# A change to a kernel

A Trainium2 kernel in raw Bass. Each change is traced through the code before it is run; then its result is given, and at the end why.

## The inputs

From the reference program:

~~~python
D_MODEL = 1024
BATCH = 1
SEQ = 512
DEPTH = 1
HEAD_DIM = 64
SB_HEADS = 8
SB_WIDTH = SB_HEADS * HEAD_DIM
RW_HEADS = 8
RW_WIDTH = RW_HEADS * HEAD_DIM
DECAY_LORA = 64
ICLR_LORA = 64
GATE_LORA = 160
N_BRANCHES = 2
SHIFT_WIDTH = 3 * RW_WIDTH + DECAY_LORA + ICLR_LORA + GATE_LORA
IN_COLS = 3 * SB_WIDTH + SHIFT_WIDTH + N_BRANCHES * D_MODEL
N_GROUPS = 4
EXPERTS_PER_GROUP = 8
N_EXPERTS = N_GROUPS * EXPERTS_PER_GROUP
TOP_K_IN_GROUP = 2
D_EXPERT = 512
Q_BLOCK = 128
NORM_EPS = 1e-6
GN_EPS = 64e-5
L2_EPS = 1e-12
kernel_name = 'hybrid_stickbreak_rwkv7_hmoe_block'
_drawn_inputs = setup_inputs
def setup_inputs(seed: int = 0) -> dict:
    key = jax.random.key(seed)
    ks = jax.random.split(key, 32)
    f32 = jnp.float32
    L = DEPTH
    def nrm(k, shape, scale):
        return jax.random.normal(k, shape, f32) * scale
    return {
        'x': nrm(ks[0], (BATCH, SEQ, D_MODEL), 1.0),
        'c': nrm(ks[1], (BATCH, D_MODEL), 1.0),
        'w_mod': nrm(ks[2], (L, D_MODEL, 6 * D_MODEL), 0.5 * D_MODEL ** -0.5),
        'b_mod': nrm(ks[3], (L, 6 * D_MODEL), 0.01),
        'norm_gains': 1.0 + nrm(ks[4], (L, 4, D_MODEL), 0.02),
        'w_in': nrm(ks[5], (L, D_MODEL, IN_COLS), D_MODEL ** -0.5),
        'gate_bias': nrm(ks[6], (L, N_BRANCHES * D_MODEL), 0.01),
        'shift_mu': jax.random.uniform(ks[7], (L, SHIFT_WIDTH), f32),
        'w0': nrm(ks[8], (L, RW_WIDTH), 0.5),
        'w_decay_up': nrm(ks[9], (L, DECAY_LORA, RW_WIDTH), 0.5 * DECAY_LORA ** -0.5),
        'a0': nrm(ks[10], (L, RW_WIDTH), 0.1),
        'w_iclr_up': nrm(ks[11], (L, ICLR_LORA, RW_WIDTH), ICLR_LORA ** -0.5),
        'w_gate_up': nrm(ks[12], (L, GATE_LORA, RW_WIDTH), GATE_LORA ** -0.5),
        'k_k': 0.85 + nrm(ks[13], (L, RW_WIDTH), 0.05),
        'k_a': 1.0 + nrm(ks[14], (L, RW_WIDTH), 0.05),
        'r_k': nrm(ks[15], (L, RW_HEADS, HEAD_DIM), 0.1),
        'lnx_w': 1.0 + nrm(ks[16], (L, RW_WIDTH), 0.02),
        'lnx_b': nrm(ks[17], (L, RW_WIDTH), 0.01),
        'w_o_sb': nrm(ks[18], (L, SB_WIDTH, D_MODEL), SB_WIDTH ** -0.5),
        'w_o_rw': nrm(ks[19], (L, RW_WIDTH, D_MODEL), RW_WIDTH ** -0.5),
        'w_out': nrm(ks[20], (L, D_MODEL, D_MODEL), D_MODEL ** -0.5),
        'w_group': nrm(ks[21], (L, D_MODEL, N_GROUPS), D_MODEL ** -0.5),
        'w_router': nrm(ks[22], (L, D_MODEL, N_EXPERTS), D_MODEL ** -0.5),
        'w_up1': nrm(ks[23], (L, N_EXPERTS, D_MODEL, D_EXPERT), D_MODEL ** -0.5),
        'w_up3': nrm(ks[24], (L, N_EXPERTS, D_MODEL, D_EXPERT), D_MODEL ** -0.5),
        'w_down': nrm(ks[25], (L, N_EXPERTS, D_EXPERT, D_MODEL), D_EXPERT ** -0.5),
    }
def setup_inputs(seed=0):
    import zlib
    import numpy as np
    out = dict(_drawn_inputs(seed))
    spreads = {}
    factors = {'gate_bias': 7.372, 'k_k': 4.407, 'lnx_w': 3.122, 'lnx_b': 8.0}
    for name, (base, spread) in spreads.items():
        noise = np.random.default_rng([zlib.crc32(name.encode()), seed]).standard_normal(out[name].shape)
        drawn = base * np.exp(spread * noise) if base else spread * noise
        out[name] = __import__('jax').numpy.asarray(drawn.astype(out[name].dtype))
    for name, factor in factors.items():
        out[name] = (out[name] * factor).astype(out[name].dtype)
    return out
~~~

## The kernel

This version passes the check below. Parts that the changes do not touch are left out, as marked.

~~~python
from contextlib import ExitStack
import numpy as np
import concourse.bass as bass
from concourse import mybir
F32 = mybir.dt.float32
F32R = mybir.dt.float32r
I32 = mybir.dt.int32
ALU = mybir.AluOpType
ACT = mybir.ActivationFunctionType
AX = mybir.AxisListType.X
P = 128
T = 512
D = 1024
KD = D // P
NT = T // P
# ... lines 16 to 21 left out
E = 32
EG = 8
NG = 4
CAP = 64
NSET = 3
LOOPED = 30
MAXO = 18
LAST = LOOPED + MAXO
MAXB = LAST + E - LOOPED
# ... lines 31 to 62 left out
def constants():
# ... lines 64 to 84 left out
    put("iota64", np.broadcast_to(c, (P, 64)))
    put("m64", np.broadcast_to(CAP * np.arange(8)[None, :], (P, 8)))
    put("blk18", np.broadcast_to(LOOPED + np.arange(MAXO)[None, :], (P, MAXO)))
    put("dest", np.concatenate([p + P * np.arange(4)[None, :] + T * ch - NOWHERE for ch in range(2)], 1))
    put("slot", p % CAP + CAP * np.array([[0, 1, 2, LAST, LAST + 1]]))
    put("eps", np.broadcast_to(np.array([[1e-6, 64e-5, 1.0, 0.0]]), (P, 4)))
    return m
def build(nc, x, c, w_mod, b_mod, gains, w_in, gate_bias, shift_mu, w0, w_decay_up, a0, w_iclr_up, w_gate_up,
# ... lines 93 to 95 left out
    with ctx:
# ... lines 97 to 105 left out
        with (nc.sbuf_tensor("results", [P, D], F32R) as yo, nc.sbuf_tensor("key_rows", [P, 2, T], F32) as key_rows,
              nc.sbuf_tensor("key_diagonals", [P, 2, NT, P], F32) as key_diag):
            pass
        h_lo_first = sb("h_lower_first", [P, 6, T], F32R)
        with (nc.sbuf_tensor("w_upper", [P, 3, KD, P], F32R) as w_hi, nc.sbuf_tensor("h_lower_last", [P, 2, T], F32R) as h_lo_last,
              nc.sbuf_tensor("w_lower1", [P, 4096], F32R) as w_lo1, nc.sbuf_tensor("w_lower2", [P, 4096], F32R) as w_lo2,
              nc.sbuf_tensor("between0", [P, 6 * 2048], F32), nc.sbuf_tensor("wo1_lower", [P, KD, T], F32R) as wo1_lower,
              nc.sbuf_tensor("between1", [P, 7 * 2048], F32), nc.sbuf_tensor("h_upper", [P, KD, T], F32R) as h_hi):
            pass
        with nc.sbuf_tensor("m_lower", [P, KD, T], F32R) as m_lower:
            pass
        with (nc.sbuf_tensor("over0", [P, 4096], F32), nc.sbuf_tensor("wo0_lower", [P, KD, 512], F32R) as wo0_lower,
              nc.sbuf_tensor("over1", [P, 4096 + 1024], F32), nc.sbuf_tensor("m_upper0", [P, 6, 512], F32R) as m_upper0,
              nc.sbuf_tensor("over2", [P, 7 * 2048], F32), nc.sbuf_tensor("wo0_upper0", [P, 4, 512], F32R) as wo0_upper0,
              nc.sbuf_tensor("over3", [P, 2048], F32), nc.sbuf_tensor("wo0_upper1", [P, 4, 512], F32R) as wo0_upper1,
              nc.sbuf_tensor("over4", [P, 2048], F32), nc.sbuf_tensor("m_upper1", [P, 2, 512], F32R) as m_upper1,
              nc.sbuf_tensor("over5", [P, 3072], F32), nc.sbuf_tensor("wo1_upper", [P, KD, 512], F32R) as wo1_upper):
            pass
        with (nc.sbuf_tensor("on0", [P, 3 * 4096 + 2 * 2048], F32), nc.sbuf_tensor("orw_upper0", [P, 2, D], F32R) as orw_upper0,
              nc.sbuf_tensor("on1", [P, 5 * 2048], F32), nc.sbuf_tensor("orw_upper1", [P, 2, D], F32R) as orw_upper1,
              nc.sbuf_tensor("on2", [P, 2048], F32), nc.sbuf_tensor("y_lower", [P, FT, T], F32R) as y_lo,
              nc.sbuf_tensor("on3", [P, 3 * 2048], F32), nc.sbuf_tensor("orw_lower1", [P, 2, D], F32R) as orw_lower1):
            pass
        ring = sb("ring", [P, 3, 4096])
        with nc.sbuf_tensor("below", [P, 10 * 2048], F32), nc.sbuf_tensor("sp_parts", [P, 4, ZW], F32R) as sp_parts:
            pass
        with nc.sbuf_tensor("under_back", [P, 12 * 2048 + 512], F32), nc.sbuf_tensor("back", [P, NSET, T], F32R) as back:
# ... lines 133 to 145 left out
        idx_i = sb("idx_i", [CAP, MAXB], I32)
        idx_now = sb("idx_now", [CAP, NSET], I32)
        nblk_i = sb("nblk_i", [1, 24], I32)
        ps = ctx.enter_context(nc.psum_tensor("ps", [P, 8, 512], F32))
# ... lines 150 to 153 left out
        def V(name, i=None, n=1):
            a, w = PAR[name]
            return par[:, a:a + w] if i is None else par[:, a + i:a + i + n]
# ... lines 157 to 205 left out
        gates_rw = ring[:, 2, :].rearrange("p (k t) -> p k t", k=KD)
        gated = S(5, 1)[:, 0:1024].rearrange("p (b n) -> p b n", b=2)
        eset_up = [(ring[:, 0, :], ring[:, 1, :]), (S(8, 2), S(10, 2)), (S(0, 2), S(15, 2))]
        eset_down = [(ring[:, 2, 0:2048], ring[:, 2, 2048:4096]), (S(6, 1), S(7, 1)), (S(2, 1), S(5, 1))]
        hrow = [S(14, 1)[0:CAP, 0:D], S(14, 1)[0:CAP, D:2 * D], S(13, 1)[0:CAP, D:2 * D]]
        hgT = S(12, 1)[:, 0:512].rearrange("p (k s) -> p k s", k=KD)
        sil, hid, hidT = (S(13, 1)[:, 256 * i:256 * i + 256] for i in range(3))
        acc = x1
        x1_rows = [S(i)[:, 0:D] for i in (0, 1, 15, 16)]
        route2 = ST[:, :, :].rearrange("p b n -> p (b n)")
# ... lines 216 to 221 stand in the diff
            q, o = k // 4, 512 * (k % 4)
            first, step = ((8, 2), (0, 15))[u - 1]
            return arena[:, first + q:first + q + step + 1:step, o:o + 512]
        row_out = raw[:, :, :].rearrange("p a n -> p (a n)")[:, 0:D]
        rsc = S(12, 1)
        selb = S(13, 1)[:, 0:2 * NT * MAXB].rearrange("p (c t b) -> p c t b", c=2, t=NT)
        ovb = S(13, 1)[:, 400:400 + MAXO * E].rearrange("p (m e) -> p m e", e=E)
        def rview(a, n, t):
            return rsc[:, a:a + n].rearrange("p (t n) -> p t n", t=t)
        fin_sq = S(2)[:, 0:D]
# ... lines 232 to 273 left out
        h2_moved, table_ready = sem("h2_moved"), sem("table_ready")
        logit_done, gsum_ready, oh_ready, rank_done, factor_ready, table_done, route_ready = (sem(n) for n in (
            "logit_done", "gsum_ready", "oh_ready", "rank_done", "factor_ready", "table_done", "route_ready"))
# ... lines 277 to 279 left out
        w_now_ready, back_step = sem("w_now_ready"), sem("back_step")
        back_done, back_added, yo_upper, x1_back = (sem(n) for n in (
            "back_done", "back_added", "yo_upper", "x1_back"))
# ... lines 283 to 286 left out
        BACK_BANK, FIN_BANK = (4, 6, 4, 6), (4, 6, 0, 2)
        fin_ss, fin_sum, fin_row, fin_rstd, first_ready, fin_ready = (sem(n) for n in (
            "fin_ss", "fin_sum", "fin_row", "fin_rstd", "first_ready", "fin_ready"))
# ... lines 290 to 318 left out
        before = {}
        for n, sl in enumerate(slot_of):
            shared = {1: (1, 3, 4), 3: (1, 3), 4: (1, 4)}.get(sl, (sl,))
            before[n] = max([i for i in range(n) if slot_of[i] in shared], default=None)
# ... lines 323 to 388 left out
        def _(sp):
# ... lines 390 to 427 left out
            first = lambda i, m: esrc[i][:, bass.ds(2, 1), 2048 * m:2048 * m + 2048].rearrange("p a n -> p (a n)")
            first_down = dn[:, bass.ds(2, 1), :, :].rearrange("p a k n -> p (a k) n")
            sp.wait_ge(x1_ready, 2 * NT)
            for m in range(2):
                sp.dma_start(eset_up[2][0][:, 2048 * m:2048 * m + 2048], first(0, m)).then_inc(w_in_sem[2][m], 16)
            sp.dma_start(eset_down[2][0], first_down[:, 0, :]).then_inc(w_in_sem[2][2], 16)
            sp.wait_ge(logit_done, NT)
            sp.wait_ge(h2_moved, 16 * NT)
            sp.wait_ge(hrow_in[0], 16)
            for m in range(2):
                sp.dma_start(eset_up[2][1][:, 2048 * m:2048 * m + 2048], first(1, m)).then_inc(w_in_sem[2][m], 16)
            sp.dma_start(eset_down[2][1], first_down[:, 1, :]).then_inc(w_in_sem[2][2], 16)
            with sp.Fori(0, LOOPED // NSET - 1) as it:
                for u in range(NSET):
                    sp.wait_ge(up_half, NSET * it + (u + 1))
                    load_expert(sp, u, 0, NSET * it + (NSET + u))
                    sp.wait_ge(up_done, NSET * it + (u + 1))
                    load_expert(sp, u, 1, NSET * it + (NSET + u))
                    sp.wait_ge(down_done, NSET * it + (u + 1))
                    load_expert(sp, u, 2, NSET * it + (NSET + u))
            sp.wait_ge(route_ready, 1)
            n_over = sp.value_load(nblk_i[0:1, 1:2], min_val=0, max_val=MAXO // NSET)
            with sp.If(n_over > 0):
                with sp.Fori(0, n_over) as it:
                    for u in range(NSET):
                        e = sp.value_load(nblk_i[0:1, bass.ds(NSET * it + 2 + u, 1)], min_val=0, max_val=E - 1)
                        sp.wait_ge(up_half, NSET * it + (LOOPED + u + 1 - NSET))
                        load_expert(sp, u, 0, e)
                        sp.wait_ge(up_done, NSET * it + (LOOPED + u + 1 - NSET))
                        load_expert(sp, u, 1, e)
                        sp.wait_ge(down_done, NSET * it + (LOOPED + u + 1 - NSET))
# ... lines 459 to 462 left out
            again = sp.value_load(nblk_i[0:1, 20:21], min_val=LOOPED // NSET - 1, max_val=(LOOPED + MAXO) // NSET - 1)
            for u in range(E - LOOPED):
                sp.wait_ge(up_half, NSET * again + (u + 1))
                sp.sem_inc(register_pass, 1)
                load_expert(sp, u, 0, LOOPED + u)
                sp.wait_ge(up_done, NSET * again + (u + 1))
                sp.sem_inc(register_pass, 1)
                load_expert(sp, u, 1, LOOPED + u)
                sp.wait_ge(down_done, NSET * again + (u + 1))
                sp.sem_inc(register_pass, 1)
                load_expert(sp, u, 2, LOOPED + u)
            sp.wait_ge(up_done, NSET * again + NSET)
            sp.sem_inc(register_pass, 1)
            for t in range(NT):
                sp.dma_start(x1_rows[t], h2_dram[P * t:P * t + P, :]).then_inc(h2_moved, 16)
            for t in range(NT):
                sp.wait_ge(*((first_ready, t + 1) if t < NT - 1 else (fin_ready, 1)))
                sp.dma_start(out[0, P * t:P * t + P, :], acc[:, t, :]).then_inc(out_stored, 16)
            sp.wait_ge(out_stored, 16 * NT)
        @block.gpsimd
        def _(pool):
# ... lines 484 to 525 left out
            pool.wait_ge(h2_moved, 16 * NT)
            pool.wait_ge(table_ready, 1)
# ... lines 528 to 533 left out
            pool.wait_ge(route_ready, 1)
            again = pool.value_load(nblk_i[0:1, 20:21], min_val=LOOPED // NSET - 1, max_val=(LOOPED + MAXO) // NSET - 1)
# ... lines 536 to 538 left out
            pool.wait_ge(table_ready, 2)
            nc.gpsimd.tensor_copy(w_now, w_slot[:, 0:NSET]).then_inc(w_now_ready, NSET)
            with pool.Fori(0, again) as it:
                for u in range(NSET):
                    pool.wait_ge(hg_done, NSET * it + (u + 1))
                    nc.gpsimd.tensor_copy(idx_now[:, u:u + 1], idx_i[:, bass.ds(NSET * it + (NSET + u), 1)]).then_inc(idx_link, 1)
                    pool.wait_ge(idx_link, NSET * it + (u + 1))
                    pool.sem_inc(register_pass, 1)
                    gather_rows(u, idx_now[:, u:u + 1])
                    pool.wait_ge(yo_ready, NSET * it + (u + 1))
                    nc.gpsimd.tensor_copy(w_now[:, u:u + 1], w_slot[:, bass.ds(NSET * it + (NSET + u), 1)]).then_inc(w_now_ready, 1)
            for u in range(E - LOOPED):
                pool.wait_ge(hg_done, NSET * again + (u + 1))
                pool.sem_inc(register_pass, 1)
                gather_rows(u, idx_i[:, LAST + u:LAST + u + 1])
            for t in range(NT - 1):
                pool.wait_ge(fin_row, t + 1)
                pool.wait_ge(x1_back, t + 1)
                nc.gpsimd.tensor_tensor(acc[:, t, :], acc[:, t, :], x1_rows[t], ALU.add).then_inc(first_ready, 1)
        @block.scalar
        def _(act):
            links = [0]
            def link(ins):
                links[0] += 1
                ins.then_inc(act_link, 1)
                act.wait_ge(act_link, links[0])
# ... lines 565 to 591 left out
            A(V("rs", 8, 4), V("ss", 0, 4), ACT.Exp, scale=-0.5).then_inc(rstd0, 1)
            act.wait_ge(mod_done, 1)
            def weight_upper(n):
# ... lines 595 to 598 left out
                A(upper(n), chunk(name, KD)[:, ks, cols], ACT.Copy).then_inc(w_rounded, 1)
            weight_upper(0)
            weight_upper(1)
            for k in range(KD):
# ... lines 603 to 605 left out
                if k % 2 == 0:
                    act.wait_ge(xT_done, k + 1)
                    A(h_first[:, k, :], ps[:, X_BANK[k], :], ACT.Identity, scale=V("A1", k), bias=V("SH1", k)).then_inc(xT_even, 1)
# ... lines 609 to 611 left out
                A(h_hi[:, k, :], h_first[:, k, :], ACT.Copy).then_inc(h_rounded, 1)
# ... lines 613 to 640 left out
            A(S(s_sig), S(s_sig), ACT.Exp, scale=-DECAY).then_inc(exps_ready, 1)
# ... lines 642 to 644 left out
            A(S(s_kk2), S(s_kk2), ACT.Exp, scale=-0.5).then_inc(rn_ready, 1)
# ... lines 646 to 654 left out
            for n in range(0, 3 * NCH, 2):
# ... lines 656 to 659 left out
                A(dst[64:128, cc, :, :], src[:, :, 64:128], ACT.Copy).then_inc(tr_act, 1)
            act.wait_ge(lora_in, 16 * 5)
            A(tri_r[:, 0, :], K("ntri"), ACT.Copy)
            A(tri_r[:, 1, :], K("nones"), ACT.Copy).then_inc(lora_tri, 1)
# ... lines 664 to 672 left out
            def round_term(h):
                act.wait_ge(sp_masked, h + 1)
                A(sp_hi[h % 2], e_buf[h % 2], ACT.Copy).then_inc(sp_rounded, 1)
# ... lines 676 to 681 left out
            def values_out(p):
                act.wait_ge(av_all, 2 * p + 2)
                A(S4(s_q)[:, p, :], ps[:, 6, :], ACT.Copy).then_inc(ysb_ready, 1)
# ... lines 685 to 700 left out
            def w_out_of_psum(n):
# ... lines 702 to 706 left out
                A(by_parity(chk[s_W][:, n % FT]), ps[:, 0:2, 0:256].rearrange("p h (c t) -> p h c t", t=C),
                  ACT.Copy).then_inc(invw_evac, 1)
            def swap_halves(f):
                act.wait_ge(gram_evac, 3 * f + 1)
                turned = lambda i, a: by_parity(chk[i][a:a + HD, f])[:, 1 - f % 2]
                A(turned(s_XT, HD), turned(s_W, 0), ACT.Copy)
                A(turned(s_XT, 0), turned(s_W, HD), ACT.Copy).then_inc(invt_swap, 1)
            def output_evac(n):
# ... lines 715 to 717 left out
                A(osb[:, n % 2, :], ps[:, 2 + n % 2, :], ACT.Copy).then_inc(osb_evac, 1)
# ... lines 719 to 730 left out
            for b in range(4):
                act.wait_ge(hp_done, 2 * (b // 2) + 2)
                for f0 in range(2):
                    first = 4 * (b // 2) + (b + f0) % 2
                    A(tok[s_H][:, first:first + 3:2, f0::2, :],
                      ps[:, HP_BANK[b], :].rearrange("p (c f d) -> p c f d", c=2, f=FT)[:, :, f0::2, :],
                      ACT.Copy).then_inc(hp_evac, 1)
            act.wait_ge(modc_turned, 1)
            A(shift_row, ps[:, 3, P:P + NG + E], ACT.Copy)
            link(A(prow[0:32, :], ps[0:32, 3, 0:P], ACT.Copy))
# ... lines 741 to 744 left out
            for cc in range(NCH):
# ... lines 746 to 748 left out
                A(SAs[:, cc % 2, :].rearrange("p (g b v) -> p g b v", b=2, v=HD),
                  ps[:, 4:6, 256:384].rearrange("p b (g v) -> p g b v", v=HD), ACT.Copy).then_inc(sa_evac, 1)
                act.wait_ge(yc_done, cc + 1)
                for a in (0, HD):
                    A(S4(s_y)[a:a + HD, :, C * cc:C * cc + C],
                      ps[HD - a:2 * HD - a, 7 if cc % 2 else 0, 0:256].rearrange("p (f t) -> p f t", f=FT),
                      ACT.Copy).then_inc(yc_evac, 1)
# ... lines 756 to 760 left out
            for f in range(FT):
                act.wait_ge(yrw_mean, f + 1)
                A(S4(s_y2)[:, f, :], S4(s_y)[:, f, :], ACT.Square).then_inc(gn_sq, 1)
            for f in range(FT):
                act.wait_ge(gn_sqsum, f + 1)
                link(A(S4(s_y2)[:, f, :], ps[:, GN_BANK[4 + f], :], ACT.Ln, scale=1.0 / HD, bias=eps_gn))
                A(S4(s_y2)[:, f, :], S4(s_y2)[:, f, :], ACT.Exp, scale=-0.5).then_inc(gn_rstd, 1)
            for f in range(FT):
                act.wait_ge(yrw_ready, f + 1)
                A(y_hi[f], S4(s_y)[:, f, :], ACT.Copy).then_inc(h_rounded, 1)
# ... lines 771 to 773 left out
            def output_weight_upper(half, k):
                A(wo_hi[half][k], chunk(("WO1", "WO0")[half], KD)[:, k, :], ACT.Copy).then_inc(w_rounded, 1)
            arrived(act, "WO1")
            for k in range(KD):
                output_weight_upper(0, k)
                act.wait_ge(merged_ready, k + 1)
                A(m_hi[k], merged[:, k, :], ACT.Copy).then_inc(h_rounded, 1)
# ... lines 781 to 785 left out
            for t in range(NT):
                act.wait_ge(y_done, t + 1)
                link(A(squares[:, 0:512], ps[:, t, :], ACT.Square, accum_out=V("ss", t)))
                A(V("ss", t), V("ss", t), ACT.Identity, scale=1.0 / D, bias=eps_rms).then_inc(half_squared, 1)
            for t in range(NT):
                act.wait_ge(y_done, NT + t + 1)
                A(squares[:, 0:512], ps[:, 4 + t, :], ACT.Square, accum_out=V("ss", 4 + t)).then_inc(half_squared, 1)
                act.wait_ge(half_squared, NT + t + 1)
                link(A(V("ss", 4 + t), V("ss", 4 + t), ACT.Ln, scale=1.0 / D, bias=V("ss", t)))
                A(V("rs", 4 + t), V("ss", 4 + t), ACT.Exp, scale=-0.5).then_inc(rstd1, 1)
                act.wait_ge(x1_ready, 2 * t + 2)
                if t == NT - 1:
                    act.wait_ge(x1T_done, NT + 1)
                    A(hT[:, 0:4, P * t:P * t + P], ps[:, 2, :].rearrange("p (k t) -> p k t", k=4), ACT.Copy).then_inc(x1T_evac, 1)
                link(A(squares, x1[:, t, :], ACT.Square, accum_out=V("ss", 8 + t)))
                link(A(V("ss", 8 + t), V("ss", 8 + t), ACT.Ln, scale=1.0 / D, bias=eps_rms))
                A(V("rs", 8 + t), V("ss", 8 + t), ACT.Exp, scale=-0.5).then_inc(rstd2, 1)
                if t < NT - 1:
                    act.wait_ge(x1T_done, t + 1)
                    A(hT[:, :, P * t:P * t + P], psf[:, 1024 * (t % 2):1024 * (t % 2) + D].rearrange("p (k t) -> p k t", k=KD),
                      ACT.Copy).then_inc(x1T_evac, 1)
                act.wait_ge(rstd2, t + 1)
                if t >= 2:
                    act.wait_ge(h2_moved, 16 * t)
                link(A(h2tok[:, t % 2, :], x1[:, t, :], ACT.Copy, scale=V("rs", 8 + t)))
                act.dma_start(h2_dram[P * t:P * t + P, :], h2tok[:, t % 2, :]).then_inc(h2_moved, 16)
            act.wait_ge(oh_ready, 2)
            A(rt[:, 16:32], rt[:, 0:16], ACT.Exp)
            A(rt[:, 36:40], rt[:, 32:36], ACT.Exp).then_inc(gsum_ready, 1)
# ... lines 815 to 850 stand in the diff
            def link(ins):
                links[0] += 1
                ins.then_inc(dve_link, 1)
                dve.wait_ge(dve_link, links[0])
            TT, TS, STT, CP = (nc.vector.tensor_tensor, nc.vector.tensor_scalar, nc.vector.scalar_tensor_tensor,
                               nc.vector.tensor_copy)
            nc.vector.memset(prow[:, :], 0.0).then_inc(prow_zero, 1)
            link(nc.vector.memset(silp[:, :, :], 0.0))
            nc.vector.memset(raw[:, :, 0:1], 0.0)
# ... lines 860 to 863 left out
            def mod_rows_out(j):
                dve.wait_ge(mod_done, j + 1)
                row, half = EARLY[j] // 2, EARLY[j] % 2
                CP(acc_e[:, row, 512 * half:512 * half + 512], ps[:, 5 + j % 2, :]).then_inc(acc_ready, 1)
            def late_steps(j, ks):
                acc, src = acc_l[j], chunk(f"MOD{4 + j}", KD)
                if ks[0] == 0:
                    arrived(dve, f"MOD{4 + j}")
                for k in ks:
                    if k == 0:
                        ins = TS(acc, src[:, k, :], V("silc", 0), None, ALU.mult)
                    else:
                        ins = STT(acc, src[:, k, :], V("silc", k), acc, ALU.mult, ALU.add)
# ... lines 877 to 887 left out
            for t in range(NT):
                TS(xn[:, t, :], xin[:, t, :], V("rs", 8 + t), None, ALU.mult).then_inc(xn_ready, 1)
            mod_rows_out(0)
            dve.wait_ge(rows_turned, 1)
            CP(par[:, 0:NROW], ps[:, 7, P:P + NROW])
            CP(par[:, PAR["bmod"][0]:PAR["bmod"][0] + 3 * KD], ps[:, 7, 2 * P:2 * P + 3 * KD]).then_inc(par_ready, 1)
            mod_rows_out(1)
            dve.wait_ge(par_ready, 1)
            def modulation_columns(half):
# ... lines 897 to 900 left out
                STT(V("A1", at, 4), V("A1", at, 4), 1.0, V("g0", at, 4), ALU.add, ALU.mult).then_inc(modcol_ready, 1)
# ... lines 902 to 923 left out
            for n, (m, dst, r_) in enumerate(order):
# ... lines 925 to 929 left out
                STT(dst, dst, V("mu", m)[0:r_, :], b[:, 1:T + 1], ALU.mult, ALU.add).then_inc(shifted, 1)
# ... lines 931 to 959 left out
            link(STT(ARv[:, :, 0, :], P3(s_kk), -1.0, P3(s_sig), ALU.mult, ALU.mult))
# ... lines 961 to 967 left out
            for f in range(FT):
                ins = STT(S4(s_a)[:, f, :], S4(s_r)[:, f, :], V("rk", f), S4(s_k)[:, f, :], ALU.mult, ALU.mult)
# ... lines 970 to 972 left out
            link(CP(PC[:, :], P3(s_P)[:, :, C - 1]))
            link(TT(S(s_Kd), S(s_k), S(s_Pi), ALU.mult))
            pcb = PC[:, :].rearrange("p (g o) -> p g o", o=1).broadcast_to((P, FT * NCH, C))
# ... lines 976 to 984 left out
            for n in range(1, 3 * NCH, 2):
# ... lines 986 to 989 left out
                CP(dst[64:128, cc, :, :], src[:, :, 64:128]).then_inc(tr_dve, 1)
            dve.wait_ge(tr_done, 3 * NCH)
            for p in range(NH // 2):
                if p >= 1:
                    dve.wait_ge(av_all, 2 * p)
                for i in range(2):
                    dve.wait_ge(log_ready, 2 * p + i + 1)
                    STT(e_buf[i], z_of[i], 0.0, l_buf[i], ALU.max, ALU.add).then_inc(sp_ready, 1)
# ... lines 998 to 1004 left out
            for j in range(NH):
                dve.wait_ge(lcol_done, j + 1)
                TT(own[:, j % 4], ps[:, LATE_BANK[j], :].rearrange("p (q n) -> p q n", q=4),
                   K("ident").rearrange("p (o n) -> p o n", o=1).broadcast_to((P, 4, P)), ALU.mult).then_inc(lcol_evac, 1)
# ... lines 1009 to 1057 left out
            for cc in range(NCH):
                if cc == 0:
                    dve.wait_ge(hp_evac, 8)
                    CP(Zs[:, :], tok[s_H][:, 0, :, :].rearrange("p f v -> p (f v)")).then_inc(zc_evac, 1)
# ... lines 1062 to 1066 left out
                if cc < NCH - 1:
                    if cc == 0:
                        dve.wait_ge(st_done, 1)
                        CP(ST[:, 1, :], ps[:, 6, 0:256]).then_inc(st_evac, 1)
                    else:
                        dve.wait_ge(st_evac, cc)
                        pc1 = PCv[:, :, cc:cc + 1].broadcast_to((P, FT, HD))
# ... lines 1074 to 1077 left out
            for f in range(FT):
                dve.wait_ge(gn_sum, f + 1)
                STT(S4(s_y)[:, f, :], ps[:, GN_BANK[f], :], -1.0 / HD, S4(s_y)[:, f, :], ALU.mult, ALU.add).then_inc(yrw_mean, 1)
            for f in range(FT):
# ... lines 1082 to 1084 left out
                link(STT(y, y, V("lnw", f), S4(s_bonus)[:, f, :], ALU.mult, ALU.add))
                STT(y, y, V("lnb", f), S4(s_g)[:, f, :], ALU.add, ALU.mult).then_inc(yrw_ready, 1)
# ... lines 1087 to 1108 left out
            bc = lambda a, n: a.broadcast_to((P, a.shape[1], n))
            ident3 = K("ident").rearrange("p (o q) -> p o q", o=1)
            io = K("iota64").rearrange("p (o n) -> p o n", o=1)
            o1 = lambda a: a.rearrange("p (t o) -> p t o", o=1)
            R = rview
            ohg, tmg = R(144, 16, 4), R(160, 16, 4)
            gmax, i_g, m1, m2, i1, i2 = (o1(rt[:, a:a + 4]) for a in (40, 44, 48, 52, 56, 60))
            ml, tme, oh1, oh2, oh = (R(a, 128, 4) for a in (176, 304, 432, 560, 688))
            def logits_out(t):
                dve.wait_ge(logit_done, t + 1)
                return STT(logits[:, t, :], ps[:, 4 + t, 0:NG + E], V("rs", 8 + t), shift_row, ALU.mult, ALU.add)
            def choose(t0):
                t1 = t0 + 2
                of = lambda a: a[:, t0:t1]
                def first_max(vals, n, mx, oh_, tmp, idx):
                    link(TT(of(tmp), of(vals), bc(of(mx), n), ALU.is_lt))
                    link(STT(of(tmp), of(tmp), 64.0, io[:, :, 0:n].broadcast_to((P, 2, n)), ALU.mult, ALU.add))
                    link(nc.vector.tensor_reduce(of(idx), of(tmp), AX, ALU.min))
                    link(TT(of(oh_), io[:, :, 0:n].broadcast_to((P, 2, n)), bc(of(idx), n), ALU.is_equal))
# ... lines 1128 to 1130 left out
                og = of(ohg).rearrange("p t (g o) -> p t g o", o=1).broadcast_to((P, 2, NG, EG))
# ... lines 1132 to 1137 left out
                link(STT(of(ml), of(oh1), -2 * BIG, of(ml), ALU.mult, ALU.add))
                link(nc.vector.tensor_reduce(of(m2), of(ml), AX, ALU.max))
                first_max(ml, E, m2, oh2, tme, i2)
                link(TT(of(o1(rt[:, 32:36])), of(m2), of(m1), ALU.subtract))
                TT(of(oh), of(oh1), of(oh2), ALU.add).then_inc(oh_ready, 1)
            for t in range(NT):
# ... lines 1144 to 1152 left out
                STT(x1[:, t, 512:1024], y_late[:, t, :], V("rs", 4 + t), x1[:, t, 512:1024], ALU.mult, ALU.add).then_inc(x1_ready, 1)
                STT(x1[:, t, 0:512], y, V("rs", 4 + t), x1[:, t, 0:512], ALU.mult, ALU.add).then_inc(x1_ready, 1)
            dve.wait_ge(x1T_done, NT)
            CP(hT[:, 4:KD, P * (NT - 1):P * NT], ps[:, 3, :].rearrange("p (k t) -> p k t", k=4)).then_inc(x1T_evac, 1)
# ... lines 1157 to 1163 left out
            STT(turn.rearrange("p (c t) -> p c t", c=2), i_g.rearrange("p t o -> p o t").broadcast_to((P, 2, NT)), -float(EG),
                i12.rearrange("p (c t) -> p c t", c=2), ALU.mult, ALU.add)
            link(TS(place, i12, float(LOOPED), float(MAXO), ALU.is_ge, ALU.mult))
# ... lines 1167 to 1171 left out
            link(TT(cmp7, cnt.rearrange("p (o e) -> p o e", o=1).broadcast_to((P, 7, E)),
                    K("m64")[:, 1:8].rearrange("p (m o) -> p m o", o=1).broadcast_to((P, 7, E)), ALU.is_gt))
            link(nc.vector.tensor_reduce(nov.rearrange("p (e o) -> p e o", o=1), cmp7.rearrange("p m e -> p e m"), AX, ALU.add))
            link(nc.vector.tensor_tensor_scan(ends, K("ones")[:, 0:E], nov, float(LOOPED), ALU.mult, ALU.add))
# ... lines 1176 to 1178 left out
            rk_, bs_, q_, blk_, rr = (rt[:, 200 + N2 * a:200 + N2 * a + N2] for a in range(5))
            by_choice = lambda a: a.rearrange("p (c t) e -> p c (t e)", c=2)
            link(TT(by_choice(tm12), rk_all.rearrange("p (o n) -> p o n", o=1).broadcast_to((P, 2, NT * E)),
                    by_choice(oh12), ALU.mult))
            link(nc.vector.tensor_reduce(o1(rk_), tm12, AX, ALU.add))
            link(TT(tm12, oh12, base.rearrange("p (o e) -> p o e", o=1).broadcast_to((P, N2, E)), ALU.mult))
            link(nc.vector.tensor_reduce(o1(bs_), tm12, AX, ALU.add))
            c7 = R(944, 7 * N2, N2)
            link(TT(c7, o1(rk_).broadcast_to((P, N2, 7)),
                    K("m64")[:, 1:8].rearrange("p (o m) -> p o m", o=1).broadcast_to((P, N2, 7)), ALU.is_ge))
            link(nc.vector.tensor_reduce(o1(q_), c7, AX, ALU.add))
            link(STT(blk_, bs_, -1.0, q_, ALU.add, ALU.add))
            link(TT(blk_, blk_, place, ALU.subtract))
            link(STT(blk_, q_, 0.0, blk_, ALU.is_gt, ALU.mult))
            TT(blk_, blk_, place, ALU.add)
            link(STT(rk_, turn, 2.0, rk_, ALU.mult, ALU.add))
            link(STT(rr, q_, -float(CAP), rk_, ALU.mult, ALU.add))
            link(TS(turn, rr, float(CAP), -float(CAP), ALU.is_ge, ALU.mult))
            link(TT(rr, rr, turn, ALU.add))
            TT(R(1168, 512, N2), io[:, :, 0:CAP].broadcast_to((P, N2, CAP)), o1(rr).broadcast_to((P, N2, CAP)), ALU.is_equal)
            ohb = selb.rearrange("p c t b -> p (c t) b")
            for i in range(N2):
                TS(ohb[:, i, :], K("iota64")[:, 0:MAXB], blk_[:, i:i + 1], K("dest")[:, i:i + 1], ALU.is_equal, ALU.mult).then_inc(factor_ready, 1)
            dve.wait_ge(table_done, 1)
            second, where = rt[:, 300:300 + MAXB], rt[:, 360:360 + MAXB]
# ... lines 1204 to 1209 stand in the diff
            over_e = rt[0:1, 260:260 + MAXO]
            link(nc.vector.tensor_reduce(over_e.rearrange("p (m o) -> p m o", o=1), ov[0:1], AX, ALU.add))
            link(TS(over_e, over_e, float(E - 1), None, ALU.min))
            link(CP(nblk_i[0:1, 2:2 + MAXO], over_e))
            lt6 = rt[0:1, 280:280 + MAXO // NSET]
            link(TT(lt6, K("blk18")[0:1, 0:MAXO:NSET], ends[0:1, E - 1:E].broadcast_to((1, MAXO // NSET)), ALU.is_lt))
            link(nc.vector.tensor_reduce(rt[0:1, 288:289], lt6, AX, ALU.add))
# ... lines 1217 to 1226 stand in the diff
            link(STT(rt[:, 68:72], rt[:, 36:40], 1.0, rt[:, 64:68], ALU.add, ALU.mult))
            link(nc.vector.reciprocal(routf[:, 0:4], rt[:, 68:72]))
            link(TT(routf[:, 4:8], routf[:, 0:4], rt[:, 36:40], ALU.mult))
            nc.vector.reciprocal(std2, V("rs", 8, NT))
            ohw = selw.rearrange("p c t b -> p (c t) b")
            for i in range(N2):
                TS(ohw[:, i, :], K("iota64")[:, 0:MAXB], blk_[:, i:i + 1], routf[:, i:i + 1], ALU.is_equal, ALU.mult).then_inc(factor_ready, 1)
            CP(slot_key, K("slot")[:, 0:NSET]).then_inc(back_step, 1)
            dve.wait_ge(route_ready, 1)
            again = dve.value_load(nblk_i[0:1, 20:21], min_val=LOOPED // NSET - 1, max_val=(LOOPED + MAXO) // NSET - 1)
            def rows_turned_in(count):
                dve.wait_ge(hg_done, count)
# ... lines 1239 to 1249 stand in the diff
                    o = HD - a
                    last = STT(yo[o:o + HD, h:h + 512], ps[a:a + HD, DOWN_BANK, :], weight[a:a + HD, :],
                               yo[a:a + HD, h:h + 512].bitcast(F32), ALU.mult, ALU.subtract)
                last.then_inc(yo_ready, 1)
            turn_steps = 2 * NSET + 1
            def back_rows(u, turn):
                b, slot = back[:, u, :], slot_key[:, u:u + 1]
                if u == 0:
                    dve.wait_ge(back_step, turn_steps * turn + 1)
                TS(b, key_rows[:, 0, :], slot, None, ALU.is_equal).then_inc(back_step, 1)
                dve.wait_ge(back_step, turn_steps * turn + (2 * u + 2))
                STT(b, key_rows[:, 1, :], slot, b.bitcast(F32), ALU.is_equal, ALU.add).then_inc(back_step, 1)
                if u == NSET - 1:
                    dve.wait_ge(back_step, turn_steps * turn + turn_steps)
                    TS(slot_key, slot_key, float(NSET * CAP), None, ALU.add).then_inc(back_step, 1)
            def expert_dve(before, rows, weight, first=False, last=False):
                if not first:
                    add_back(0, NT * before - 3)
                    add_back(1, NT * before - 2)
                rows()
                dve.wait_ge(sil_ready, before + 1)
# ... lines 1271 to 1276 stand in the diff
                    add_back(2, NT * before - 1)
# ... lines 1278 to 1288 stand in the diff
                expert_dve(u, lambda: back_rows(u, 0), w_now[:, u:u + 1], first=(u == 0))
            with dve.Fori(0, again) as it:
                for u in range(NSET):
                    expert_dve(NSET * it + (NSET + u), lambda: back_rows(u, it + 1), w_now[:, u:u + 1])
            def back_rows_last(u):
                b, slot = back[:, u, :], K("slot")[:, NSET + u:NSET + u + 1]
                link(TS(b, key_rows[:, 0, :], slot, None, ALU.is_equal))
                STT(b, key_rows[:, 1, :], slot, b.bitcast(F32), ALU.is_equal, ALU.add)
            for u in range(E - LOOPED):
                expert_dve(NSET * again + (NSET + u), lambda: back_rows_last(u), w_slot[:, LAST + u:LAST + u + 1],
                           last=(u == E - LOOPED - 1))
# ... lines 1300 to 1309 stand in the diff
            last_added(2)
            scaled_row(1).then_inc(fin_row, 1)
# ... lines 1312 to 1319 stand in the diff
            ident = K("ident")
            pe.wait_ge(consts_in, 16)
            def mod_rows(i):
                w = chunk(f"MOD{EARLY[i]}", KD)
                arrived(pe, f"MOD{EARLY[i]}")
                if i >= 2:
                    pe.wait_ge(acc_ready, i - 1)
                for k in range(KD):
                    q = 32 * (k % 4)
# ... lines 1329 to 1734 left out
            oh = rview(688, 128, 4)
            def ranks(t0):
                pe.wait_ge(oh_ready, t0 // 2 + 1)
                mm(ps[:, 4, E * t0:E * (t0 + 2)], K("before"), oh[:, t0:t0 + 2, :], start=(t0 == 0), stop=False, skip_group_check=True)
                for q in (t0, t0 + 1):
                    last = mm(ps[:, 4, E * (q + 1):E * (NT + 1)].rearrange("p (t e) -> p t e", e=E), K("ones"),
                              oh[:, q:q + 1, :].broadcast_to((P, NT - q, E)), start=False, stop=(q == NT - 1), skip_group_check=True)
# ... lines 1742 to 1745 left out
            for ch in range(2):
                ohr = rview(1168 + 256 * ch, 256, 4)
                for t in range(NT):
                    pe.wait_ge(factor_ready, NT * ch + t + 1)
                    for hf in range(2):
                        last = mm(ps[64 * hf:64 * hf + 64, 3, 0:MAXB], ohr[:, t, :], selb[:, ch, t, :], start=(ch == 0 and t == 0),
                                  stop=(ch == 1 and t == NT - 1))
            last.then_inc(table_done, 1)
            idle_products(2)
            def turn_rows(u, count):
                pe.wait_ge(hrow_in[u], count * 16)
                pe.sem_inc(register_pass, 1)
                hv = hrow[u].rearrange("p (q k) -> p k q", k=KD)
                for k in range(KD):
                    last = tr(ps[:, 0, CAP * k:CAP * k + CAP], hv[:, k, :], ident[0:CAP, 0:CAP])
                last.then_inc(hg_done, 1)
# ... lines 1762 to 1765 left out
            def expert_up(u, it, before):
                pe.wait_ge(hg_ready, NSET * it + (u + 1))
                pe.wait_ge(w_in_sem[u][0], it * 32 + 32)
                for k in range(KD):
                    if k == KD // 2:
                        last.then_inc(up_half, 1)
                        if before is not None:
                            pe.wait_ge(yo_ready, before)
                            pe.wait_ge(back_added, NT * before - 3)
                            for t in range(2):
                                send_back((u - 1) % NSET, t, BACK_BANK[t]).then_inc(back_done, 1)
                        pe.wait_ge(w_in_sem[u][1], it * 32 + 32)
                    for hf in range(2):
                        last = mm(ps[64 * hf:64 * hf + 64, UP_BANK, :].rearrange("p (m n) -> p m n", m=2), hgT[:, k, :],
                                  up_pair(u, k)[:, :, 256 * hf:256 * hf + 256], start=(k == 0), stop=(k == KD - 1))
                last.then_inc(up_done, 1)
            def expert_down(u, it, before):
                pe.wait_ge(hid_ready, NSET * it + (u + 1))
# ... lines 1784 to 1786 left out
                if before is not None:
                    pe.wait_ge(back_added, NT * before - 1)
                    for t in (2, 3):
                        send_back((u - 1) % NSET, t, BACK_BANK[t]).then_inc(back_done, 1)
                pe.wait_ge(ht_ready, NSET * it + (u + 1))
                pe.wait_ge(w_in_sem[u][2], it * down_in(u) + down_in(u))
                hv2 = hidT.rearrange("p (j h s) -> p j h s", j=2, h=2)
                for k in range(4):
                    wd = eset_down[u][k // 2].rearrange("p (k n) -> p k n", k=2)
                    for hf in range(2):
                        last = mm(ps[64 * hf:64 * hf + 64, DOWN_BANK, :], hv2[:, k % 2, k // 2, :],
# ... lines 1798 to 1824 stand in the diff
            expert(0, again + 1, NSET * again + NSET)
            expert(1, again + 1, NSET * again + (NSET + 1), last=True)
            pe.wait_ge(yo_ready, NSET * again + (NSET + 2))
            pe.wait_ge(back_added, NT * NSET * again + (NT * (NSET + 1) + 1))
            pe.sem_inc(register_pass, 1)
            for t in range(NT):
                send_back(1, t, FIN_BANK[t]).then_inc(fin_sum, 1)
_INS = ['x', 'c', 'w_mod', 'b_mod', 'norm_gains', 'w_in', 'gate_bias', 'shift_mu', 'w0', 'w_decay_up', 'a0',
        'w_iclr_up', 'w_gate_up', 'k_k', 'k_a', 'r_k', 'lnx_w', 'lnx_b', 'w_o_sb', 'w_o_rw', 'w_out',
# ... lines 1834 to 1849 left out
~~~

## The check

Each version is built for the chip and then run in the instruction-level simulator with its race detector on. The run must end, and the outputs must be finite and agree with the reference within bounds. A version can fail by a data race, a semaphore race, a deadlock, NaN or inf, wrong values, a read of memory that it has not written, or a refusal by the build. The simulator fills memory that was never written with NaN and refuses most reads of bytes that still belong to an earlier tile. The race detector takes semaphore waits and drains, with what follows from them, as order. Queue order serves between TensorE's matmuls and transposes, except in the row-tile case below; on another engine it does not order a compute instruction's write after an earlier compute instruction's read, whatever the distance. It also counts as data races, when nothing orders them, two engines on one PSUM bank and 32-partition quadrant, reads included; two matmuls from different row tiles of one tiling mode into one bank and quadrant; and two Pool instructions in which different Q7 cores both read or both write the same 16 partitions, the cores being counted from each operand's start partition. A wait on an engine's compute instruction covers its earlier compute instructions. Most reads of SBUF or PSUM bytes last written under another tensor's name are refused, padding included.

## Change 1, to the kernel above

~~~diff
--- before.py
+++ after.py
@@ -216,6 +216,10 @@
         key, w_slot, w_now, std2 = route2[:, 0:2 * NT], route2[:, 8:8 + MAXB], route2[:, 64:64 + NSET], route2[:, 72:72 + NT]
         slot_key = route2[:, 80:80 + NSET]
         selw = SAs[:, :, :].rearrange("p b n -> p (b n)")[:, 0:2 * NT * MAXB].rearrange("p (c t b) -> p c t b", c=2, t=NT)
+        def two_banks(a):
+            return a.rearrange("p (h n) -> p h n", h=2)
+        def whole(t):
+            return ps[:, FIN_BANK[t]:FIN_BANK[t] + 2, :]
         def up_pair(u, k):
             if u == 0:
                 return ring[:, 0:2, 512 * k:512 * k + 512]
@@ -815,36 +819,37 @@
             act.wait_ge(route_ready, 1)
             nc.scalar.preload_act_table_set("silu_and_others")
             again = act.value_load(nblk_i[0:1, 20:21], min_val=LOOPED // NSET - 1, max_val=(LOOPED + MAXO) // NSET - 1)
-            def expert_act(blocks, weight):
+            def expert_act(blocks, weight, loaded=None):
                 act.wait_ge(up_done, blocks)
                 A(sil, ps[:, UP_BANK, 0:256], ACT.Silu).then_inc(sil_ready, 1)
+                if loaded is not None:
+                    act.wait_ge(w_now_ready, loaded)
                 act.wait_ge(down_done, blocks)
                 for a, h in ((0, 0), (HD, 512)):
                     last = A(yo[a:a + HD, h:h + 512], ps[a:a + HD, DOWN_BANK, :], ACT.Copy, scale=weight[a:a + HD, :])
                 last.then_inc(yo_upper, 1)
             for u in range(NSET):
-                if u == 0:
-                    act.wait_ge(w_now_ready, NSET)
-                expert_act(u + 1, w_now[:, u:u + 1])
+                expert_act(u + 1, w_now[:, u:u + 1], NSET)
             with act.Fori(0, again) as it:
                 for u in range(NSET):
-                    act.wait_ge(w_now_ready, NSET * it + (NSET + u + 1))
-                    expert_act(NSET * it + (NSET + u + 1), w_now[:, u:u + 1])
+                    expert_act(NSET * it + (NSET + u + 1), w_now[:, u:u + 1], NSET * it + (NSET + u + 1))
             expert_act(NSET * again + (NSET + 1), w_slot[:, LAST:LAST + 1])
+            expert_act(NSET * again + (NSET + 2), w_slot[:, LAST + 1:LAST + 2])
             act.wait_ge(h2_moved, 2 * 16 * NT)
-            for t in range(2):
+            def x1_scaled(t):
                 A(x1_rows[t], x1_rows[t], ACT.Copy, scale=std2[:, t:t + 1]).then_inc(x1_back, 1)
-            expert_act(NSET * again + (NSET + 2), w_slot[:, LAST + 1:LAST + 2])
+            x1_scaled(0)
+            x1_scaled(1)
             nc.scalar.preload_act_table_set("natural_log_exp_and_others")
             def square_sum(t):
                 act.wait_ge(fin_ss, t + 1)
-                link(A(fin_sq, acc[:, t, :], ACT.Square, accum_out=V("ss", 12 + t)))
+                link(A(two_banks(fin_sq), whole(t), ACT.Square, accum_out=V("ss", 12 + t)))
                 link(A(V("ss", 12 + t), V("ss", 12 + t), ACT.Ln, scale=1.0 / D, bias=eps_rms))
                 A(V("rs", 12 + t), V("ss", 12 + t), ACT.Exp, scale=-0.5).then_inc(fin_rstd, 1)
-            for t in range(2, NT):
-                A(x1_rows[t], x1_rows[t], ACT.Copy, scale=std2[:, t:t + 1]).then_inc(x1_back, 1)
             for t in range(NT):
                 square_sum(t)
+                if t == 0:
+                    x1_scaled(2)
         @block.vector
         def _(dve):
             links = [0]
@@ -1204,6 +1209,10 @@
             link(TS(where, ps[:, 3, 0:MAXB], float(NOWHERE), None, ALU.add))
             link(TS(second, where, float(T), -float(T), ALU.is_ge, ALU.mult))
             TT(idx_i[:, :], where[0:CAP], second[0:CAP], ALU.add).then_inc(table_ready, 1)
+            link(STT(key, blk_, float(CAP), rr, ALU.mult, ALU.add))
+            for c in range(2):
+                TT(key_diag[:, c], ident3.broadcast_to((P, NT, P)), o1(key[:, NT * c:NT * c + NT]).broadcast_to((P, NT, P)),
+                   ALU.mult).then_inc(factor_ready, 1)
             ov = ovb
             b18 = K("blk18")[0:1, :].rearrange("p (m o) -> p m o", o=1).broadcast_to((1, MAXO, E))
             link(TT(ov[0:1], ends[0:1].rearrange("p (o e) -> p o e", o=1).broadcast_to((1, MAXO, E)), b18, ALU.is_le))
@@ -1217,10 +1226,6 @@
             link(CP(nblk_i[0:1, 1:2], rt[0:1, 288:289]))
             link(TS(nblk_i[0:1, 0:1], rt[0:1, 288:289], float(LOOPED // NSET), None, ALU.add))
             TS(nblk_i[0:1, 20:21], rt[0:1, 288:289], float(LOOPED // NSET - 1), None, ALU.add).then_inc(route_ready, 1)
-            link(STT(key, blk_, float(CAP), rr, ALU.mult, ALU.add))
-            for c in range(2):
-                TT(key_diag[:, c], ident3.broadcast_to((P, NT, P)), o1(key[:, NT * c:NT * c + NT]).broadcast_to((P, NT, P)),
-                   ALU.mult).then_inc(factor_ready, 1)
             dve.wait_ge(gsum_ready, 1)
             gs = o1(rt[:, 64:68])
             link(nc.vector.tensor_reduce(gs, rt[:, 16:32].rearrange("p (t n) -> p t n", t=NT), AX, ALU.add))
@@ -1239,11 +1244,9 @@
                 for k in range(KD):
                     last = TS(hgT[:, k, :], ps[:, 0, CAP * k:CAP * k + CAP], V("A1", k), V("SH1", k), ALU.mult, ALU.add)
                 last.then_inc(hg_ready, 1)
-            def two(a):
-                return a.rearrange("p (h n) -> p h n", h=2)
             def add_back(t, sent):
                 dve.wait_ge(back_done, sent)
-                TT(two(acc[:, t, :]), two(acc[:, t, :]), ps[:, BACK_BANK[t]:BACK_BANK[t] + 2, :], ALU.add).then_inc(back_added, 1)
+                TT(two_banks(acc[:, t, :]), two_banks(acc[:, t, :]), ps[:, BACK_BANK[t]:BACK_BANK[t] + 2, :], ALU.add).then_inc(back_added, 1)
             def yo_lower(blocks, weight):
                 dve.wait_ge(yo_upper, blocks)
                 for a, h in ((0, 0), (HD, 512)):
@@ -1271,6 +1274,10 @@
                 TT(hid, sil, ps[:, UP_BANK, 256:512], ALU.mult).then_inc(hid_ready, 1)
                 dve.wait_ge(ht_done, before + 1)
                 CP(hidT, ps[:, 1, 0:256]).then_inc(ht_ready, 1)
+                if first:
+                    dve.wait_ge(table_done, 3)
+                    CP(w_slot, ps[:, BACK_BANK[0], 0:MAXB]).then_inc(table_ready, 1)
+                    dve.wait_ge(table_ready, 2)
                 if not last:
                     rows_turned_in(before + 2)
                 if not first:
@@ -1278,11 +1285,8 @@
                     add_back(3, NT * before)
                 yo_lower(before + 1, weight)
             rows_turned_in(1)
-            dve.wait_ge(table_done, 3)
+            dve.wait_ge(table_done, 2)
             CP(key_rows[:, :, :], ps[:, BACK_BANK[1]:BACK_BANK[1] + 2, :]).then_inc(back_added, 1)
-            dve.wait_ge(table_done, 2)
-            CP(w_slot, ps[:, BACK_BANK[0], 0:MAXB]).then_inc(table_ready, 1)
-            dve.wait_ge(table_ready, 2)
             dve.wait_ge(back_added, 1)
             dve.wait_ge(zeroed, 2)
             for u in range(NSET):
@@ -1300,10 +1304,10 @@
             row2 = row_out.rearrange("p (h n) -> p h n", h=2)
             def last_added(t):
                 dve.wait_ge(fin_sum, t + 1)
-                TT(two(acc[:, t, :]), two(acc[:, t, :]), ps[:, FIN_BANK[t]:FIN_BANK[t] + 2, :], ALU.add).then_inc(fin_ss, 1)
+                TT(whole(t), two_banks(acc[:, t, :]), whole(t), ALU.add).then_inc(fin_ss, 1)
             def scaled_row(t):
                 dve.wait_ge(fin_rstd, t + 1)
-                return STT(two(acc[:, t, :]), two(acc[:, t, :]), V("rs", 12 + t), row2, ALU.mult, ALU.mult)
+                return STT(two_banks(acc[:, t, :]), whole(t), V("rs", 12 + t), row2, ALU.mult, ALU.mult)
             last_added(0)
             last_added(1)
             scaled_row(0).then_inc(fin_row, 1)
@@ -1312,8 +1316,8 @@
             last_added(3)
             scaled_row(2).then_inc(fin_row, 1)
             link(scaled_row(3))
-            dve.wait_ge(x1_back, NT)
-            TT(acc[:, 3, :], acc[:, 3, :], x1_rows[3], ALU.add).then_inc(fin_ready, 1)
+            dve.wait_ge(h2_moved, 2 * 16 * NT)
+            STT(acc[:, 3, :], x1_rows[3], std2[:, 3:4], acc[:, 3, :], ALU.mult, ALU.add).then_inc(fin_ready, 1)
         @block.tensor
         def _(pe):
             mm, tr = nc.tensor.matmul, nc.tensor.transpose
@@ -1798,27 +1802,30 @@
                                   wd[:, k % 2, 512 * hf:512 * hf + 512], start=(k == 0), stop=(k == 3))
                 last.then_inc(down_done, 1)
             for c in range(2):
-                ohr = rview(1168 + 256 * c, 256, 4)
-                for t in range(NT):
-                    pe.wait_ge(factor_ready, 2 * NT + 2 + NT * c + t + 1)
-                    for hf in range(2):
-                        last = mm(ps[64 * hf:64 * hf + 64, BACK_BANK[0], 0:MAXB], ohr[:, t, :], selw[:, c, t, :], start=(c == 0 and t == 0),
-                                  stop=(c == 1 and t == NT - 1))
-            last.then_inc(table_done, 1)
-            turn_rows(0, 1)
-            for c in range(2):
                 pe.wait_ge(factor_ready, 2 * NT + c + 1)
                 last = mm(ps[:, BACK_BANK[1] + c, :], K("ones"), key_diag[:, c].rearrange("p t q -> p (t q)"), start=True, stop=True)
             last.then_inc(table_done, 1)
-            pe.wait_ge(route_ready, 1)
-            again = pe.value_load(nblk_i[0:1, 20:21], min_val=LOOPED // NSET - 1, max_val=(LOOPED + MAXO) // NSET - 1)
+            def slot_weights():
+                for c in range(2):
+                    ohr = rview(1168 + 256 * c, 256, 4)
+                    for t in range(NT):
+                        pe.wait_ge(factor_ready, 2 * NT + 2 + NT * c + t + 1)
+                        for hf in range(2):
+                            last = mm(ps[64 * hf:64 * hf + 64, BACK_BANK[0], 0:MAXB], ohr[:, t, :], selw[:, c, t, :],
+                                      start=(c == 0 and t == 0), stop=(c == 1 and t == NT - 1))
+                last.then_inc(table_done, 1)
+            turn_rows(0, 1)
             def expert(u, turn, before, last=False):
                 expert_up(u, turn, before)
+                if before is None:
+                    slot_weights()
                 if not last:
                     turn_rows((u + 1) % NSET, turn + (1 if u + 1 < NSET else 2))
                 expert_down(u, turn, before)
             for u in range(NSET):
                 expert(u, 0, u if u else None)
+            pe.wait_ge(route_ready, 1)
+            again = pe.value_load(nblk_i[0:1, 20:21], min_val=LOOPED // NSET - 1, max_val=(LOOPED + MAXO) // NSET - 1)
             with pe.Fori(0, again) as it:
                 for u in range(NSET):
                     expert(u, it + 1, NSET * it + (NSET + u))
~~~

### Trace

1. Hunks in order.
 - Helpers: `two_banks`, `whole(t)` = banks `FIN_BANK[t]`, +1, that is 4-5, 6-7, 0-1, 2-3.
 - ACT: the `w_now_ready` wait moves behind the Silu; both tail experts come before the x1 scaling; the scaling covers t = 0, 1, 2; the square reads PSUM.
 - DVE routing: `key` and `key_diag` (two `factor_ready`) move ahead of the overflow list.
 - DVE experts: the `w_slot` copy moves into the first expert; `key_rows` waits for `table_done` 2.
 - DVE end: `last_added` writes PSUM, `scaled_row` reads it, and the last row becomes an STT on `h2_moved`.
 - PE: key products come first, the slot weights follow the first up product, and the `value_load` comes after three experts.

2. Is `factor_ready` still numbered correctly? DVE gives 8 from `selb`, 2 from `key_diag` and 8 from `selw`, in that order, so 9 and 10 are the keys and 11..18 the weights. PE waits for `2 * NT + c + 1` = 9, 10 and `2 * NT + 2 + NT * c + t + 1` = 11..18. These match.

3. Are the moved `key` inputs ready? `blk_` and `rr` are complete: a linked step follows each. Both sit in `rt` 200..239, while the overflow list uses 260..297 and `second`, `where` use 300..409. `key` itself is linked before `key_diag` reads it. The `key_diag` bytes alias `h_lower_first`, three 4096-byte parts in 12288; DVE writes them under the name PE later reads, after `dve.wait_ge(table_done, 1)`, which covers the earlier PE work. The PE read waits for the incrementing TT.

4. `table_done`: table 1, keys 2, weights 3. DVE waits for 2 before copying banks 6 and 7, and for 3 before copying bank 4. Each consumer gets its own value.

5. Could the later `w_slot` copy close a waiting cycle? First trip: PE issues the keys and `turn_rows(0, 1)`; DVE evacuates (`hg_ready` 1) and copies `key_rows`; PE does `expert_up`, `up_done` 1, then slot weights on factors that DVE raised before entering its expert part. ACT runs the Silu after `up_done` 1 without needing `w_now_ready`. DVE makes `hid`; PE does `turn_rows(1, 1)`, then `expert_down` waits for `hid_ready` 1. DVE copies `hidT`, sees `table_done` 3, copies `w_slot`, and raises `table_ready` to 2. Pool copies `w_now`, adding 3; ACT passes `w_now_ready` 3. Only then does ACT scale the down product. The old position of the ACT wait would have closed a cycle, and the diff moves it.

6. Does `turn_rows(1, 1)` depend on Pool being past `table_ready` 2? The gathers in the printed Pool loop belong to blocks `NSET * it + (NSET + u)`, so the first three lie in left-out lines before `pool.wait_ge(table_ready, 2)`. Their exact text is unseen, but nothing printed after that wait makes them.

7. Middle trip: with it = 0, u = 0 Pool waits for `yo_ready` 1 and raises `w_now_ready` to 4; ACT waits for 3+0+1 = 4 after its Silu. The Silu does not use the weight. For u = 1 and 2 in the first round the wait value 3 is already met by one increment. DVE reads `w_now` only after `yo_upper`, raised behind ACT's wait, so the Pool write is ordered for it. The tail's `w_slot` reads on ACT follow Pool's earlier wait on `table_ready`.

8. Do the slot-weight operands survive expert 0? `ohr` is S(12) columns 1168..1679; `hgT` writes 0..511. `selw` is 400 columns of `SAs`, untouched by the printed expert code. S(13) `sil`, `hid`, `hidT` overlay `selb` and `ovb`, but the PE reads of `selb` ended at `table_done` 1 and the `ovb` steps are linked. No collision.

9. Bank 4 between weights and sums: the next writer is `send_back(0, 0, 4)` in expert 1 after `pe.wait_ge(yo_ready, before)` with before = 1. DVE's `yo_lower` comes after the `w_slot` copy, so that wait covers the read. Bank 6 is covered likewise, as `key_rows` was copied earlier. Both `hf` products use all 128 contraction rows, so no two row tiles share a bank.

10. What left with PE's early `route_ready` wait? `hg_ready` 1 comes from a DVE instruction after route completion, giving the same order; `again` is loaded before the Fori that uses it, behind its own wait.

11. End arithmetic: `acc` plus the last product goes to `whole(t)`, its squares give `rs`, `scaled_row` writes `acc`, and Pool adds x1 for t = 0..2. For t = 3, the STT computes `x1_rows[3] * std2 + acc`, with the row left unscaled by ACT. The old scaling of that row is gone, so it is scaled once.

12. Operand rules: `last_added` has one SBUF and one PSUM input and fp32 PSUM output; `scaled_row` has one PSUM tensor input, plus the row in SBUF. The Trainium skill's PSUM page permits one tensor input from PSUM per Vector instruction and 4-byte Vector writes there. All start at partition 0.

13. Do ACT and DVE collide on FIN banks? ACT reads 4-5 after `fin_ss` 1 while DVE writes 6-7 and PE may write 0-3: different banks. `scaled_row(0)` waits for `fin_rstd` 1, raised after ACT's linked square. The same holds for each t. PE's earlier `yo_ready` wait covers former readers of banks 0-3.

14. Is the `acc[:, t]` overwrite after `last_added`'s read ordered on DVE? Queue order would not serve. `scaled_row(t)` waits for `fin_rstd` t+1, which ACT raises after waiting for `fin_ss` t+1, the completion of that very TT. Closed. `last_added` reads `acc` after `fin_sum`, whose PE side waited for every `back_added`: 1 + 4(3·again + 4) = 12·again + 17, the printed count.

15. `x1_back` now ends at 3; Pool needs at most 3. The third comes after `square_sum(0)`, which needs DVE and PE only. DVE waits for `h2_moved` 128 = 64 stores + 64 loads, all increments landed, so x1 row 3 is complete. `scaled_row(3)` is linked before the STT. `std2` was written long before, covered by `back_step` waits, and reaches ACT through later DVE-to-PE semaphores.

16. The riskiest new access is the in-place PSUM sum shared with ACT, closed by `fin_ss` and `fin_rstd`; the riskiest ordering, the late `w_slot`, is closed by ACT's wait standing behind the Silu. No fault was found; the forecast is a pass, with the left-out Pool lines the residual doubt.

Verdict before the run: it passes the check (chance of passing: 87 in 100).

### Result

The version passed the check. It also gave the right result on a Trainium2 chip.

## Why change 1 passed

A near version deadlocked:

~~~text
DeadlockException: Deadlock detected!
simulate(): machine quiescent with 12 timeline(s) still parked — deadlock:
  Core 0: DVE waits for ACT, ACT waits for PL, PL waits for DVE.
  The program has branches, so an instruction said to be still to come may never run.
  Core 0: DVE is stuck at I-2606 (TensorTensor, kernel.py:1275): sil_ready (Sem239) is 0 and must be >= 1. ACT I-1452 (Activation, kernel.py:824) would add 1, but comes 1 instruction after I-1451, where ACT is stuck; 7 more instructions would add to it.
[cut]
~~~

From that version to this one:

~~~diff
--- before.py
+++ after.py
@@ -820,7 +820,9 @@
             nc.scalar.preload_act_table_set("silu_and_others")
             again = act.value_load(nblk_i[0:1, 20:21], min_val=LOOPED // NSET - 1, max_val=(LOOPED + MAXO) // NSET - 1)
-            def expert_act(blocks, weight):
+            def expert_act(blocks, weight, loaded=None):
                 act.wait_ge(up_done, blocks)
                 A(sil, ps[:, UP_BANK, 0:256], ACT.Silu).then_inc(sil_ready, 1)
+                if loaded is not None:
+                    act.wait_ge(w_now_ready, loaded)
                 act.wait_ge(down_done, blocks)
                 for a, h in ((0, 0), (HD, 512)):
@@ -828,11 +830,8 @@
                 last.then_inc(yo_upper, 1)
             for u in range(NSET):
-                if u == 0:
-                    act.wait_ge(w_now_ready, NSET)
-                expert_act(u + 1, w_now[:, u:u + 1])
+                expert_act(u + 1, w_now[:, u:u + 1], NSET)
             with act.Fori(0, again) as it:
                 for u in range(NSET):
-                    act.wait_ge(w_now_ready, NSET * it + (NSET + u + 1))
-                    expert_act(NSET * it + (NSET + u + 1), w_now[:, u:u + 1])
+                    expert_act(NSET * it + (NSET + u + 1), w_now[:, u:u + 1], NSET * it + (NSET + u + 1))
             expert_act(NSET * again + (NSET + 1), w_slot[:, LAST:LAST + 1])
             expert_act(NSET * again + (NSET + 2), w_slot[:, LAST + 1:LAST + 2])
~~~

The riskiest move puts the `w_slot` copy inside the first expert. DVE now runs `CP(w_slot, ps[:, BACK_BANK[0], 0:MAXB]).then_inc(table_ready, 1)` only after `hid` and the `hidT` copy. `hid` needs `sil_ready`, and Pool passes `pool.wait_ge(table_ready, 2)` only after that copy, before raising `w_now_ready` to 3.

If ACT waits for `w_now_ready` ahead of the Silu, the three engines form a ring. The near version kept `act.wait_ge(w_now_ready, NSET)` in front of `expert_act`. Its message names that ring: DVE is stuck at a TensorTensor with `sil_ready` 0, needing 1, and ACT's I-1452 would add it but sits one instruction behind the stuck I-1451. I-1451 is likely the `w_now_ready` wait and Pool's wait likely `table_ready`; those two lines are cut.

This version puts `act.wait_ge(w_now_ready, loaded)` after the Silu, which does not read the weight, and before the `yo` copies, which do. The deciding rule comes from code and message: each engine runs its own stream in order, so a wait holds back the increments behind it. In the loop Pool raises `w_now_ready` after `yo_ready` of an earlier block, so the moved wait is still met there.

The trace in hindsight. The forecast was right. Step 5 decided it: it walked the first trip through `table_ready` 2 and `w_now_ready` 3, and said the old wait position "would have closed a cycle", which the near version's deadlock confirms.

Step 3 has one false number: "the overflow list uses 260..297". `over_e` covers 260..277, `lt6` 280..285 and the count column 288, so the range ends at 288. `blk_` and `rr` in 200..239 stay clear either way.

Recounted and correct: `factor_ready` 9, 10 and 11..18, the `back_added` total 12·again + 17, `h2_moved` 128, and 400 columns of `selw`.

Step 6 rested on left-out Pool lines for the first gathers. The completed run settles that doubt about progress.

To carry over. When a producer's copy moves later into a loop body's first trip, follow every wait between it and its consumers across the engines. A consumer's wait must stand after the increments that the moved copy itself depends on, and still before the first read of the data.
